# A change to a kernel

A Trainium2 kernel in raw Bass. Each change is traced through the code before it is run; then its result is given, and at the end why.

## The inputs

From the reference program:

~~~python
D_MODEL = 1024
BATCH = 1
SEQ = 256
DEPTH = 1
D_RNN = 1024
RNN_BLOCKS = 16
RNN_BW = D_RNN // RNN_BLOCKS
CONV_W = 4
LRU_C = 8.0
N_HEADS = 16
N_KV = 4
HEAD_DIM = 64
GROUP = N_HEADS // N_KV
WINDOW = 128
BLOCK_Q = 128
Q_DIM = N_HEADS * HEAD_DIM
KV_DIM = N_KV * HEAD_DIM
N_EXPERTS = 32
TOP_K = 4
D_FF = 1024
SWIGLU_LIMIT = 7.0
SWIGLU_ALPHA = 1.702
MOE_BLOCK = 128
EPS = 1e-6
SPLITS = (D_RNN, D_RNN, Q_DIM, KV_DIM, KV_DIM, D_MODEL, D_MODEL)
D_IN = sum(SPLITS)
DEPTH_2 = 2
N_MIXERS = 2
N_CONV_LAYERS = (DEPTH_2 + 1) // 2
N_ATTN_LAYERS = DEPTH_2 // 2
D_FF_2 = 2816
CONV_WIDTH = 3
N_HEADS_2 = D_MODEL // HEAD_DIM
DILATION_GROUPS = ((128, 1), (512, 4), (2048, 16))
N_GROUPS = len(DILATION_GROUPS)
BLOCK = 128
N_BUCKETS = 32
MAX_EXACT = N_BUCKETS // 2
MAX_DISTANCE = 2048
RMS_EPS = 1e-6
NEG_INF = -1e30
_drawn_inputs = setup_inputs
def setup_inputs(seed=0):
    out = dict(first_inputs(seed))
    for name, value in second_inputs(seed + 1).items():
        if name != "x":
            out[name + "_2"] = value
    return out
def setup_inputs(seed=0):
    import zlib
    import numpy as np
    out = dict(_drawn_inputs(seed))
    spreads = {}
    factors = {'norm_post_ffn': 2.717,
     'rg_b_a': 8.0,
     'rg_b_x': 5.773,
     'moe_b1': 5.608,
     'moe_b2': 6.661,
     'attn_q_gain_2': 8.0,
     'attn_k_gain_2': 8.0,
     'norm_ffn2_2': 2.806,
     'rel_bias_2': 2.982}
    for name, (base, spread) in spreads.items():
        noise = np.random.default_rng([zlib.crc32(name.encode()), seed]).standard_normal(out[name].shape)
        drawn = base * np.exp(spread * noise) if base else spread * noise
        out[name] = __import__('jax').numpy.asarray(drawn.astype(out[name].dtype))
    for name, factor in factors.items():
        out[name] = (out[name] * factor).astype(out[name].dtype)
    return out
~~~

## The kernel

This version passes the check below. Parts that the changes do not touch are left out, as marked.

~~~python
import math
from contextlib import contextmanager
import numpy as np
import concourse.bass as bass
from concourse import mybir
P = 128
D = 1024
S = 256
DC = D // P
TT = S // P
KV = 4
HEADS = 16
HD = 64
# ... lines 14 to 20 left out
N_GROUPS = 3
# ... lines 22 to 37 left out
def constants():
# ... lines 39 to 41 left out
    before = np.triu(np.ones((P, P), f), 1)
# ... lines 43 to 58 left out
class Steps:
    def __init__(self, eng, sem):
        self.eng, self.sem, self.n = eng, sem, 0
        self.k = 0
# ... lines 63 to 66 left out
    def wait(self):
        self.eng.wait_ge(self.sem, self.n)
# ... lines 69 to 72 left out
    def loop(self, start, end, per):
        base, k = self.n, self.k
        with self.eng.Fori(start, end) as i:
            self.n = base + (i - start) * per
            yield i
        assert self.k - k == per, (self.k - k, per)
        self.n = base + (end - start) * per
class Unit:
# ... lines 81 to 88 stand in the diff
        for pair in range(self.T // 2):
            for k0 in range(0, self.kc, DC):
                for t in (2 * pair, 2 * pair + 1):
                    u = Unit(n, t, k0, min(DC, self.kc - k0), k0 == 0, k0 + DC >= self.kc)
                    self.units.append(u)
                    if u.last:
                        self.end[t] = n + 1
                    n += 1
        self.N = n - n0
def block_program(nc, A, out, phases="ABCD"):
    f32, f32r, i32, u32 = mybir.dt.float32, mybir.dt.float32r, mybir.dt.int32, mybir.dt.uint32
    ALU, ACT, AX = mybir.AluOpType, mybir.ActivationFunctionType, mybir.AxisListType
    ds = bass.ds
    top = nc.sbuf_usable_end
    KB = 1024
    class Region:
        def __init__(self, offset):
            self.o = offset
        def __call__(self, name, free, dt=f32):
            n = (int(np.prod(free)) * 4 + 31) // 32 * 32
            assert self.o + n <= top, (name, self.o + n, top)
            t = nc.alloc_sbuf_tensor_at(name, [P] + list(free), dt, offset=self.o)
            self.o += n
            return t
    r0 = Region((nc.sbuf_base + 63) // 64 * 64)
    PRM = r0("PRM", [NPAR])
    SM = r0("SM", [4 * P])
    IDENT, FLIP, BEFORE, SLOT = (SM[:, i * P:(i + 1) * P] for i in range(4))
# ... lines 117 to 127 left out
    STAT = r0("STAT", [8, 2])
# ... lines 129 to 137 left out
    spare0 = r0.o
# ... lines 139 to 141 left out
    hn0 = r0.o
    HN = r0("HN", [2, DC, S], f32r)
    HNH, HNL = HN[:, 0], HN[:, 1]
    work0 = r0.o
    PS = nc.alloc_psum_tensor("PS", [P, 8 * 512], f32)
    bank = [PS[:, b * 512:(b + 1) * 512] for b in range(8)]
    bias_rows = nc.dram_tensor("bias_rows", [N_GROUPS, HEADS, 384], f32, kind="Internal").ap()
    made = {}
    def sem(name):
        if name not in made:
            made[name] = nc.alloc_semaphore(name)
        return made[name]
    raw_loaded = [sem(f"raw_loaded{s}") for s in range(4)]
    hi_done, lo_done = sem("hi_done"), sem("lo_done")
    mm_done, half_out, evacuated = sem("mm_done"), sem("half_out"), sem("evacuated")
    def cols(w, where=lambda pair: 2 * P * pair):
        v = w.rearrange("(k p) n -> p k n", p=P)
        def src(pair, k0, kc):
            c = where(pair)
# ... lines 161 to 166 stand in the diff
                   Layer("wor", 8, cols(A["w_o_rnn"][0])),
                   Layer("woa", 8, cols(A["w_o_attn"][0])),
                   Layer("wout", 8, cols(A["w_out"][0]))]
    def ffn_layers(tag, w_in, w_out):
        return [Layer(f"gate{tag}", FC, cols(w_in)),
                Layer(f"up{tag}", FC, cols(w_in, lambda pair: FF2 + 2 * P * pair)),
                Layer(f"down{tag}", DC, cols(w_out), FC)]
    if "C" in phases:
        layers += ffn_layers("1_0", A["ffn1_w_in_2"][0], A["ffn1_w_out_2"][0])
        w = A["conv_w_in_2"][0]
        layers += [Layer("conv_cu", 16, cols(w, lambda pair: D + pair % 2 * D + 2 * P * (pair // 2))),
                   Layer("conv_b", 8, cols(w)),
                   Layer("conv_out", 8, cols(A["conv_w_out_2"][0]))]
        layers += ffn_layers("2_0", A["ffn2_w_in_2"][0], A["ffn2_w_out_2"][0])
# ... lines 181 to 196 stand in the diff
    SLOTS_W = 4
    stops = sorted({by_name[x].n0 for x in fresh if by_name[x].n0} | {n})
    ADA_PAIRS = 24
    ADA_FIRST = 8
    w_ada = A["w_ada"][0].rearrange("(k p) n -> p k n", p=P)
# ... lines 202 to 212 left out
    def load_stream(sp, G0, G1):
        for G in range(G0, G1):
# ... lines 215 to 223 left out
            else:
                L, u = unit[i]
                sp.dma_start(RAW[G % 4][:, 0:u.kc, :], L.src(u.tile // 2, u.k0, u.kc)).then_inc(raw_loaded[G % 4], 16)
    def raw_slot(kind, i):
        return place_of[kind, i] % 4
    def wait_raw(eng, kind, i):
        G = place_of[kind, i]
        eng.wait_ge(raw_loaded[G % 4], 16 * (G // 4 + 1))
    def split_tile(half, n):
        kc = unit[n][1].kc
# ... lines 234 to 237 left out
    def hi_tile(act, n):
        wait_raw(act, "unit", n // 2 * 2)
        if n >= SLOTS_W:
            before = n - SLOTS_W
            act.wait_ge(mm_done, before // 2 * 2 + 2 if unit[before][0].tok else before + 1)
        act_f(split_tile(0, n), raw_tile(n), ACT.Copy).then_inc(hi_done, 1)
    def lo_tile(dve, n):
        dve.wait_ge(hi_done, n + 1)
        vec.tensor_tensor(split_tile(1, n), raw_tile(n), split_tile(0, n).bitcast(f32), ALU.subtract).then_inc(lo_done, 1)
    def first_splits(eng, L, make):
        for n in range(L.n0, L.n0 + SLOTS_W):
            make(eng, n)
    def run_layer(eng, L, make, work, behind=None):
        stop = min(x for x in stops if x > L.n0)
# ... lines 252 to 274 stand in the diff
                hi, lo = split_tile(0, u.n), split_tile(1, u.n)
                nc.tensor.matmul(both, hi[:, k, :], x2[:, :, kx, :], start=start, stop=False)
                ins = nc.tensor.matmul(half, lo[:, k, :], x2[:, 0, kx, :], start=False, stop=stop)
            else:
                tt, s = u.n % 2, u.n % SLOTS_W // 2 * 2
                w2 = WS[:, :, :].rearrange("p t (s k n) -> p t s k n", s=SLOTS_W, k=DC)[:, :, s:s + 2, k, :]
                both = both.rearrange("p (t s n) -> p t s n", t=2, s=2)
                half = half.rearrange("p (s n) -> p s n", s=2)
                x = slice(tt * P, (tt + 1) * P)
                nc.tensor.matmul(both, x2[:, 0, kx, x], w2, start=start, stop=False)
                ins = nc.tensor.matmul(half, x2[:, 1, kx, x], w2[:, 0], start=False, stop=stop)
            if k == u.kc - 1:
                ins.then_inc(mm_done, 1)
        many, cut = defer
# ... lines 289 to 294 stand in the diff
        if after is not None:
            for t in range(many):
                after(t)
        for u in L.units[many:]:
            for k in range(u.kc):
                chunk_of(u, k)
# ... lines 301 to 309 stand in the diff
    def add_half(dve, L, t, dst, scale=1.0):
        dve.wait_ge(half_out, L.t0 + t + 1)
        if isinstance(scale, float) and scale == 1.0:
            ins = TTN(dst, tile_bank(L, t), dst, ALU.add)
        else:
            ins = STT(dst, tile_bank(L, t), scale, dst, ALU.mult, ALU.add)
        ins.then_inc(evacuated, 1)
    def own_sum(dve, L, t):
        dve.wait_ge(evacuated, L.t0 + t + 1)
# ... lines 319 to 323 left out
    act_f, vec = nc.scalar.activation, nc.vector
    TS, TTN, STT = vec.tensor_scalar, vec.tensor_tensor, vec.scalar_tensor_tensor
# ... lines 326 to 329 left out
    class Feed:
        count = 0
        def __init__(self, gain, base, columns=False):
            self.f, self.gain, self.base = Feed.count, gain, base
            self.h, self.k = Norm.splits, Norm.count
            Feed.count += 1
            Norm.count += 0 if columns else 1
            Norm.splits += 1
        def act_chunk(self, act, c):
            act.wait_ge(sem("added_x"), self.base + c + 1)
            act_f(HNH[:, c, :], XT[:, c, :], ACT.Copy, scale=self.gain(c)).then_inc(sem("hn_hi"), 1)
            if DC * self.f + c >= 4:
                act.wait_ge(sem("sq_summed"), DC * self.f + c - 3)
            act_f(SQ[:, c % 4, :], XT[:, c, :], ACT.Square).then_inc(sem("sq_ready"), 1)
        def dve_chunk(self, dve, c):
            dve.wait_ge(sem("hn_hi"), DC * self.h + c + 1)
            STT(HNL[:, c, :], XT[:, c, :], self.gain(c), HNH[:, c, :].bitcast(f32), ALU.mult, ALU.subtract).then_inc(sem("hn_lo"), 1)
# ... lines 347 to 358 left out
        def pe_mean(self, pe, columns=False):
            pe.wait_ge(sem("sq_summed"), DC * self.f + DC)
            if columns:
                for tt in range(TT):
                    nc.tensor.matmul(bank[7][:, tt:tt + 1], SSUM[:, tt * P:(tt + 1) * P], MEAN[:, 0:1], start=True,
                                     stop=True).then_inc(sem("column_mean"), 1)
            else:
                nc.tensor.matmul(bank[6][:, 0:S], MEAN[:, :], SSUM[:, :], start=True, stop=True).then_inc(sem("mean_done"), 1)
        def act_root(self, act):
            act.wait_ge(sem("mean_done"), self.k + 1)
            act_f(SD[:, :], bank[6][:, 0:S], ACT.Sqrt, bias=EPSC[:, 0:1]).then_inc(sem("root_done"), 1)
# ... lines 370 to 373 left out
    own = {}
# ... lines 375 to 377 left out
    def setup_sp(sp):
        sp.dma_start(PRM[:, :], A["params"]).then_inc(sem("prm_loaded"), 16)
        sp.dma_start(XT[:, :, :], A["xT"]).then_inc(sem("x_loaded"), 16)
        load_stream(sp, 0, 4)
        sp.dma_start(SM[:, :], A["small"]).then_inc(sem("small_loaded"), 16)
        sp.dma_start(SINK[:, 0, :], A["sinks"]).then_inc(sem("sinks_loaded"), 16)
        load_stream(sp, 4, place_of["unit", by_name["gate1_0"].n0])
    def setup_pool(pool):
        nc.gpsimd.memset(MEAN[:, :], 1.0 / D).then_inc(sem("filled"), 1)
# ... lines 387 to 395 left out
    def mixer():
# ... lines 397 to 412 left out
        ES = [ru(f"AES{i}", [S]) for i in range(2)]
# ... lines 414 to 426 left out
        NU = 2 * HEADS
# ... lines 428 to 449 left out
        def act(act):
# ... lines 451 to 476 left out
            def exp(u):
                x, b = u // 2, u % 2
                n = (b + 1) * P
                act.wait_ge(sem("a_max"), u + 1)
                act_f(ES[b][:, 0:n], ES[b][:, 0:n], ACT.Exp, bias=STAT[:, 0, b:b + 1],
                      accum_out=STAT[:, 1, b:b + 1]).then_inc(sem("a_exp"), 1)
                act_f(STAT[:, 2, b:b + 1], SINK[:, 0, x:x + 1], ACT.Exp,
                      bias=STAT[:, 0, b:b + 1]).then_inc(sem("a_sink"), 1)
            def behind(s):
# ... lines 486 to 514 left out
            def work_win(t):
                part = WIN_PART[t]
# ... lines 517 to 552 left out
        def pe(pe):
# ... lines 554 to 591 left out
            def scores(u):
# ... lines 593 to 602 left out
            def turn_keys(u):
                b = u % 2
                pe.wait_ge(sem("a_exp"), u + 1)
                if u == 0:
                    pe.wait_ge(sem("v_ready"), 1)
                else:
                    pe.wait_ge(sem("a_ET"), u)
                for kb in range(b + 1):
                    last = nc.tensor.transpose(bank[6][:, kb * P:(kb + 1) * P], ES[b][:, kb * P:(kb + 1) * P], IDENT)
                last.then_inc(sem("a_T"), 1)
            def weigh(u):
                x, b = u // 2, u % 2
                pe.wait_ge(sem("a_ET"), u + 1)
                if u:
                    pe.wait_ge(sem("a_out"), u)
                for kb in range(b + 1):
                    last = nc.tensor.matmul(bank[7][:, 0:HD], ET[b][:, kb * P:(kb + 1) * P],
                                            VT[:, kb, x // 4 * HD:(x // 4 + 1) * HD], start=kb == 0, stop=kb == b)
                last.then_inc(sem("a_pv"), 1)
            def turn_out(m):
                pe.wait_ge(sem("a_out"), 4 * m + 4)
                if m:
                    pe.wait_ge(sem("ya_lo"), m)
                else:
                    pe.wait_ge(sem("ada_ready"), 3)
                for tt in range(TT):
                    last = nc.tensor.transpose(bank[5][:, tt * P:(tt + 1) * P], OT[:, tt, m * P:(m + 1) * P], IDENT)
                last.then_inc(sem("o_T"), 1)
            def behind(s):
# ... lines 632 to 657 left out
        def dve(dve):
# ... lines 659 to 686 left out
            def take_ada(r0, r1, parts):
                cols = slice(r0 * DC, r1 * DC)
# ... lines 689 to 711 left out
            def peak(u):
# ... lines 713 to 726 left out
            def take_weights(u):
# ... lines 728 to 736 left out
            def out(u):
                x, b = u // 2, u % 2
                dve.wait_ge(sem("a_pv"), u + 1)
                o.wait()
                TS(OT[:, b, x * HD:(x + 1) * HD], bank[7][:, 0:HD], STAT[:, 4, b:b + 1], None, ALU.mult).then_inc(sem("a_out"), 1)
            def behind(s):
# ... lines 743 to 853 left out
    rs = Region(small_at)
# ... lines 855 to 863 left out
    GSC = rs("GSC", [8])
# ... lines 865 to 870 left out
    class Blocks:
        def __init__(self, eng, name):
            self.eng, self.reg = eng, eng.alloc_register(f"blocks_{name}")
            eng.reg_mov(self.reg, 1)
# ... lines 875 to 907 left out
    def experts():
# ... lines 909 to 920 left out
        def act(act):
# ... lines 922 to 932 left out
            for tt in range(TT):
                act.wait_ge(sem("top_ready"), tt + 1)
                act_f(EXV[:, tt, :], TOPV[:, tt, 0:TOPK], ACT.Exp, bias=GSC[:, tt:tt + 1],
                      accum_out=GSC[:, 2 + tt:3 + tt]).then_inc(sem("top_exp"), 1)
# ... lines 937 to 962 left out
            for tt in range(TT):
                act_f(H2F[:, 4 * tt:4 * tt + 4, :], ACC[:, tt, :].rearrange("p (a s) -> p a s", a=4), ACT.Square,
                      accum_out=STAT[:, 5, tt:tt + 1]).then_inc(sem("ff_sq"), 1)
# ... lines 966 to 1063 left out
        def dve(dve):
# ... lines 1065 to 1077 left out
            for tt in range(TT):
# ... lines 1079 to 1082 left out
                for k in range(TOPK):
                    first = k == 0
# ... lines 1085 to 1165 left out
    class Update:
        def __init__(self, L, DX, then, scale=1.0, rooted=True):
            self.L, self.DX, self.then, self.scale, self.rooted, self.base = L, DX, then, scale, rooted, updates["chunks"]
            updates["chunks"] += DC
        def act(self, act):
            def work(t):
                take_half(act, self.L, t, self.DX[:, t, :], scale=self.scale)
                if self.then is not None:
                    self.then.act_chunk(act, t)
            run_layer(act, self.L, hi_tile, work)
        def dve(self, dve):
            def work(t):
                d = self.DX[:, t, :]
                add_half(dve, self.L, t, d, self.scale)
                own_sum(dve, self.L, t)
                if self.rooted:
                    own["dve"].link(TTN(d, d, RS[:, :], ALU.mult))
                TTN(XT[:, t, :], XT[:, t, :], d, ALU.add).then_inc(sem("added_x"), 1)
                if self.then is not None:
                    self.then.dve_chunk(dve, t)
            run_layer(dve, self.L, lo_tile, work)
        def pe(self, pe, x2, feed=None):
            products(pe, self.L, x2, feed=feed)
    ffn_count = [0]
    OPENING = (3, 6)
    def ffn(tag, norm, make_then):
        rg = Region(work0)
# ... lines 1193 to 1196 left out
        DX = rg(f"DX{tag}", [DC, S])
        gate, up, down = (by_name[f"{x}{tag}"] for x in ("gate", "up", "down"))
        then = make_then()
        update = Update(down, DX, then, 0.5)
        turn = ffn_count[0]
# ... lines 1202 to 1228 left out
        def pe(pe):
            products(pe, gate, HN, feed=norm.wait_chunk, after=lambda t: norm.pe_mean(pe) if t == 0 else None, defer=OPENING)
            products(pe, up, HN)
            update.pe(pe, MI, feed=lambda pe, k: pe.wait_ge(sem("mid_done"), turn * FC + k + 1))
        def dve(dve):
            def work_gate(t):
# ... lines 1235 to 1238 left out
                TTN(GATE[:, t, :], GATE[:, t, :], RS[:, :], ALU.mult).then_inc(sem("rooted"), 1)
            def lower_mid(t):
                dve.wait_ge(sem("mid_hi"), turn * FC + t + 1)
                TTN(MIL[:, t, :], GATE[:, t, :], MIH[:, t, :].bitcast(f32), ALU.subtract).then_inc(sem("mid_done"), 1)
            def work_up(t):
                add_half(dve, up, t, UP[:, t % 4, :])
                own_sum(dve, up, t)
                dve.wait_ge(sem("gated"), turn * FC + t + 1)
                TTN(GATE[:, t, :], GATE[:, t, :], UP[:, t % 4, :], ALU.mult).then_inc(sem("mid_mult"), 1)
# ... lines 1248 to 1254 left out
    def conv_mixer(norm, make_then):
        rg = Region(work0)
# ... lines 1257 to 1262 left out
        DX = rg("DXC", [DC, S])
# ... lines 1264 to 1267 left out
        update = Update(co, DX, then)
        def part(t):
# ... lines 1270 to 1272 left out
        def act(act):
            def tap(m):
                act.wait_ge(sem("cv_in"), m + 1)
                act_f(CT[:, m, :], VP[:, m, 2:S + 2], ACT.Copy, scale=col("conv_w_2", m)).then_inc(sem("cv_tap"), 1)
# ... lines 1277 to 1289 left out
            def round_out(t):
                act.wait_ge(sem("cv_mult"), t + 1)
                act_f(OH[:, t, :], CT[:, t, :], ACT.Copy).then_inc(sem("cv_hi"), 1)
# ... lines 1293 to 1302 left out
        def pe(pe):
            products(pe, cu, HN, feed=norm.wait_chunk, after=lambda t: norm.pe_mean(pe) if t == 0 else None, defer=OPENING)
            products(pe, cb, HN)
            update.pe(pe, OB, feed=lambda pe, k: pe.wait_ge(sem("conv_split"), k + 1))
        def dve(dve):
# ... lines 1308 to 1317 left out
            def work_cu(t):
# ... lines 1319 to 1325 left out
                if is_u:
                    o.link(TTN(C[:, m, :], C[:, m, :], U_[:, m % 4, :], ALU.mult))
                    TTN(VP[:, m, 2:S + 2], C[:, m, :], RS2[:, :], ALU.mult).then_inc(sem("cv_in"), 1)
                if t >= 2:
                    taps_behind(t - 2)
            def lower_out(t):
                dve.wait_ge(sem("cv_hi"), t + 1)
                TTN(OL[:, t, :], CT[:, t, :], OH[:, t, :].bitcast(f32), ALU.subtract).then_inc(sem("conv_split"), 1)
            def work_b(t):
# ... lines 1335 to 1338 left out
                TTN(CT[:, t, :], CT[:, t, :], B[:, t, :], ALU.mult).then_inc(sem("cv_mult"), 1)
                if t:
                    lower_out(t - 1)
            run_layer(dve, cu, lo_tile, work_cu)
            run_layer(dve, cb, lo_tile, work_b)
            lower_out(DC - 1)
            update.dve(dve)
# ... lines 1346 to 1380 stand in the diff
                    for g in range(N_GROUPS):
                        o = (g * HEADS + c * TURN + x) * 384
                        row = flat[o:o + 384]
# ... lines 1384 to 1610 stand in the diff
        if tag in phases:
            steps += [(ffn, (f"1_{row}",), "norm_ffn1_2", row), ((conv_mixer, attention_mixer)[row], (), "norm_mix_2", row),
                      (ffn, (f"2_{row}",), "norm_ffn2_2", row)]
    def feed_of(j, base):
        _, _, gain, row = steps[j]
        return Feed(lambda c: col(gain, row * DC + c), base, columns=steps[j][0] is attention_mixer)
    def run_steps():
        first = feed_of(0, updates["chunks"] - DC)
# ... lines 1619 to 1625 left out
        norm = first
        for j, (step, args, _, _) in enumerate(steps):
# ... lines 1628 to 1632 left out
            norm = made_feeds[0]
# ... lines 1634 to 1646 left out
    with nc.Block() as block:
# ... lines 1648 to 1656 left out
        def _(act):
            own["act"] = Steps(act, sem("act_own"))
# ... lines 1659 to 1661 left out
        def _(dve):
            own["dve"] = Steps(dve, sem("dve_own"))
# ... lines 1664 to 1669 left out
def columns(a):
# ... lines 1671 to 1718 left out
~~~

## The check

Each version is built for the chip and then run in the instruction-level simulator with its race detector on. The run must end, and the outputs must be finite and agree with the reference within bounds. A version can fail by a data race, a semaphore race, a deadlock, NaN or inf, wrong values, a read of memory that it has not written, or a refusal by the build. The simulator fills memory that was never written with NaN and refuses most reads of bytes that still belong to an earlier tile.

## Change 1, to the kernel above

~~~diff
--- before.py
+++ after.py
@@ -81,8 +81,8 @@
     def __init__(self, n, tile, k0, kc, first, last):
         self.n, self.tile, self.k0, self.kc, self.first, self.last = n, tile, k0, kc, first, last
 class Layer:
-    def __init__(self, name, tiles, src, kc=DC, tok=False):
-        self.name, self.T, self.kc, self.src, self.tok = name, tiles, kc, src, tok
+    def __init__(self, name, tiles, src, kc=DC, tok=False, banks=4):
+        self.name, self.T, self.kc, self.src, self.tok, self.banks = name, tiles, kc, src, tok, banks
     def place(self, n0, t0):
         self.n0, self.t0, self.units, self.end = n0, t0, [], {}
         n = n0
@@ -161,6 +161,13 @@
             return v[:, k0:k0 + kc, c:c + 2 * P]
         return src
     WIN_PART = list(range(8)) + list(range(24, 28)) + list(range(16, 24)) + list(range(8, 16)) + list(range(28, 44))
+    TURN = 4
+    TURN_TILES = 18
+    TURN_V = 6
+    def qkv_column(pair):
+        h, p = pair // (TURN_TILES // 2), pair % (TURN_TILES // 2)
+        g, part = (p, 2) if p < N_GROUPS else ((p - N_GROUPS) // 2, (p - N_GROUPS) % 2)
+        return 3 * D * g + part * D + TURN * HD * h
     layers = []
     if "A" in phases:
         layers += [Layer("win", 44, cols(A["w_in"][0], lambda pair: P * WIN_PART[2 * pair])),
@@ -181,16 +188,17 @@
     if "D" in phases:
         layers += ffn_layers("1_1", A["ffn1_w_in_2"][1], A["ffn1_w_out_2"][1])
         qkv = A["attn_w_qkv_2"][0]
-        layers += [Layer("qk", 48, cols(qkv, lambda pair: 3 * D * (pair // 8) + 2 * P * (pair % 8)), tok=True),
-                   Layer("v", 24, cols(qkv, lambda pair: 3 * D * (pair // 4) + 2 * D + 2 * P * (pair % 4)), tok=True),
-                   Layer("attn_out", 8, cols(A["attn_w_out_2"][0]))]
+        layers += [Layer("qkv", 72, cols(qkv, lambda pair: qkv_column(pair)), tok=True, banks=3),
+                   Layer("attn_out", 8, cols(A["attn_w_out_2"][0]), banks=3)]
         layers += ffn_layers("2_1", A["ffn2_w_in_2"][1], A["ffn2_w_out_2"][1])
     fresh = {layers[0].name} if layers else set()
     if "B" in phases and "C" in phases:
         fresh.add("gate1_0")
     n = t = 0
+    before_banks = 4
     for L in layers:
         L.place(n, t)
+        L.fresh_banks, before_banks = L.banks != before_banks, L.banks
         n, t = n + L.N, t + L.T
     by_name = {L.name: L for L in layers}
     unit = [(L, u) for L in layers for u in L.units]
@@ -252,23 +260,30 @@
         for u in L.units:
             if u.last:
                 work(u.tile)
-            if u.n + SLOTS_W < stop:
+            if not L.tok and u.n + SLOTS_W < stop:
+                make(eng, u.n + SLOTS_W)
+            elif L.tok and u.n % 2:
+                make(eng, u.n + SLOTS_W - 1)
                 make(eng, u.n + SLOTS_W)
             if u.last and behind is not None:
                 behind(u.tile)
-    def products(pe, L, x2, feed=None, after=None, defer=(0, 0)):
+    def dense_bank(L, t):
+        return bank[(L.t0 + t) % 4] if L.banks == 4 else bank[t % L.banks]
+    def products(pe, L, x2, feed=None, after=None, defer=(0, 0), between=None):
         fed = set()
         def chunk_of(u, k):
             if k == 0:
                 if not L.tok or u.n % 2 == 0:
                     pe.wait_ge(lo_done, u.n + (2 if L.tok else 1))
-                if u.first and L.t0 + u.tile >= 4:
-                    pe.wait_ge(evacuated, L.t0 + u.tile - 3)
+                if u.first and u.tile < L.banks and L.fresh_banks:
+                    pe.wait_ge(evacuated, L.t0)
+                elif u.first and L.t0 + u.tile >= L.banks:
+                    pe.wait_ge(evacuated, L.t0 + u.tile - L.banks + 1)
             kx = u.k0 + k
             if feed is not None and kx not in fed:
                 feed(pe, kx)
                 fed.add(kx)
-            both = bank[(L.t0 + u.tile) % 4][:, :]
+            both = dense_bank(L, u.tile)[:, :]
             half = both[:, 0:S]
             start, stop = u.first and k == 0, u.last and k == u.kc - 1
             if not L.tok:
@@ -289,6 +304,8 @@
         for u in L.units[:many]:
             for k in range(cut):
                 chunk_of(u, k)
+            if between is not None:
+                between(u.tile)
         for k in range(cut, DC):
             for u in L.units[:many]:
                 chunk_of(u, k)
@@ -301,9 +318,9 @@
             if after is not None and u.last:
                 after(u.tile)
     def tile_bank(L, t):
-        return bank[(L.t0 + t) % 4][:, 0:S]
+        return dense_bank(L, t)[:, 0:S]
     def tile_half(L, t):
-        return bank[(L.t0 + t) % 4][:, S:2 * S]
+        return dense_bank(L, t)[:, S:2 * S]
     def take_half(act, L, t, dst, func=ACT.Copy, **scaling):
         act.wait_ge(mm_done, L.end[t])
         act_f(dst, tile_half(L, t), func, **scaling).then_inc(half_out, 1)
@@ -1346,35 +1363,33 @@
         phase(pool=pool, act=act, pe=pe, dve=dve)
     def attention_mixer(norm, make_then):
         rg = Region(work0)
-        QK = rg("QK", [2 * N_GROUPS, DC, S])
-        VV = rg("VV", [N_GROUPS, TT, D])
-        stage = rg.o
+        QK = rg("QK", [2, 2 * N_GROUPS, 2, S])
+        VV = rg("VV", [2, N_GROUPS * TT, TURN * HD])
         QRAW = [rg(f"QRAW{i}", [S]) for i in range(4)]
         QSQ = [rg(f"QSQ{i}", [S]) for i in range(2)]
         QNR = [rg(f"QNR{i}", [S]) for i in range(4)]
         QST = rg("QST", [4, 4])
-        rh = Region(hn0)
-        QS = [rh(f"QS{i}", [N_GROUPS, S]) for i in range(2)]
-        KS = [rh(f"KS{i}", [N_GROUPS, S]) for i in range(2)]
-        assert rh.o <= work0
-        rs = Region(stage)
-        ES = [rs(f"ES{i}", [N_GROUPS * S]) for i in range(2)]
-        ETX = [rs(f"ETX{i}", [N_GROUPS * S]) for i in range(2)]
+        ES = [rg(f"ES{i}", [N_GROUPS * S]) for i in range(2)]
+        ETX = [rg(f"ETX{i}", [N_GROUPS * S]) for i in range(2)]
+        OXB = rg("OXB", [2, DC, S], f32r)
+        OXH, OXL = OXB[:, 0], OXB[:, 1]
+        DX = rg("DXT", [DC, S])
         UB = [Region(ub0 + i * 3 * KB)(f"UB{i}", [N_GROUPS, S]) for i in range(4)]
         OTB = [Region(spare0 + (5 + 4 * i) * KB)(f"OT{i}", [D]) for i in range(2)]
-        ORD = Region(spare0 + 13 * KB)("ORD", [2 * N_GROUPS, P])
-        OX = Region(work0)("OX", [DC, S])
-        OXB = Region(work0 + 8 * KB)("OXB", [2, DC, S], f32r)
-        OXH, OXL = OXB[:, 0], OXB[:, 1]
-        DX = Region(work0 + 24 * KB)("DXT", [DC, S])
-        qk, vl, ao = (by_name[x] for x in ("qk", "v", "attn_out"))
+        qkv, ao = by_name["qkv"], by_name["attn_out"]
         then = make_then()
         update = Update(ao, DX, then, rooted=False)
-        TURN = 4
         NU = 2 * TURN
+        TURNS = HEADS // TURN
+        STEPS_AT = {3: (0,), 4: (1, 2), 5: (3,), 6: (4, 5), 7: (6,), 8: (7, 8, 9)}
+        OUT_AT = {11: 0, 13: 1}
+        def score_bank(n):
+            return PS[:, 3 * 512:3 * 512 + N_GROUPS * n]
+        def turn_bank(n):
+            return PS[:, 5 * 512:5 * 512 + N_GROUPS * n]
         def pool(pool):
             flat = bias_rows.rearrange("g h j -> (g h j)")
-            for c in range(HEADS // TURN):
+            for c in range(TURNS):
                 for x in range(TURN):
                     if c:
                         pool.wait_ge(sem("b_biased"), (c - 1) * NU + 2 * x + 2)
@@ -1384,227 +1399,254 @@
                         src = bass.AP(tensor=row.tensor, offset=row.offset, ap=[[1, P], [1, S]])
                         pool.dma_start(UB[x][:, g, :], src).then_inc(sem(f"ub_loaded{x}"), 16)
             then.pool(pool)
-        def place(t):
-            return t // 8, t % 8 // 2, t % 2
-        def v_chunk(t):
-            g, m, tt = place(t)
-            return VV[:, g, tt, m * S:(m + 1) * S]
+        def query(t):
+            if not 0 <= t < qkv.T or t % TURN_TILES < TURN_V:
+                return None
+            return t // TURN_TILES * (TURN_TILES - TURN_V) + t % TURN_TILES - TURN_V
+        def query_place(n):
+            return n // 12, n % 12 // 2, n % 2
         def token_root(t):
             return RSC[:, 1, t % 2:t % 2 + 1]
+        def v_chunk(t):
+            return VV[:, t // TURN_TILES % 2, t % TURN_TILES, :]
         def act(act):
-            o = own["act"]
-            def root(t):
-                act.wait_ge(sem("q_summed"), t + 1)
-                st = QST[:, t % 4, :]
+            def root(n):
+                act.wait_ge(sem("q_summed"), n + 1)
+                st = QST[:, n % 4, :]
                 act_f(st, st, ACT.Sqrt, scale=1.0 / HD, bias=EPSC[:, 0:1]).then_inc(sem("q_root"), 1)
-            def take(t):
-                act.wait_ge(sem("q_T"), t + 1)
-                i, m, tt = place(t)
-                act_f(QK[:, i, 2 * m:2 * m + 2, tt * P:(tt + 1) * P],
-                      bank[4 + t % 2][:, 0:S].rearrange("p (c n) -> p c n", c=2),
+            def take(n):
+                act.wait_ge(sem("q_T"), n + 1)
+                h, i, tt = query_place(n)
+                act_f(QK[:, h % 2, i, :, tt * P:(tt + 1) * P],
+                      bank[5 + n % 2][:, 0:S].rearrange("p (c n) -> p c n", c=2),
                       ACT.Copy, scale=QKG[:, i:i + 1]).then_inc(sem("q_taken"), 1)
-            def square(t):
-                act.wait_ge(evacuated, qk.t0 + t + 1)
-                act_f(QSQ[t % 2][:, :], QRAW[t % 4][:, :], ACT.Square).then_inc(sem("q_sq"), 1)
-            def behind(t):
-                if 1 <= t <= qk.T:
-                    square(t - 1)
-                if 2 <= t <= qk.T + 1:
-                    root(t - 2)
-                if 4 <= t <= qk.T + 3:
-                    take(t - 4)
-            def work_qk(t):
+            def square(n, t):
+                act.wait_ge(evacuated, qkv.t0 + t + 1)
+                act_f(QSQ[n % 2][:, :], QRAW[n % 4][:, :], ACT.Square).then_inc(sem("q_sq"), 1)
+            def exp(c, u):
+                U, b = c * NU + u, u % 2
+                n = N_GROUPS * (b + 1) * P
+                act.wait_ge(sem("b_max"), U + 1)
+                act_f(ES[b][:, 0:n], ES[b][:, 0:n], ACT.Exp, bias=STAT[:, 0, b:b + 1],
+                      accum_out=STAT[:, 1, b:b + 1]).then_inc(sem("b_exp"), 1)
+            def take_weights(c, u):
+                U, b = c * NU + u, u % 2
+                n = (b + 1) * P
+                act.wait_ge(sem("b_T"), U + 1)
+                if U >= 2:
+                    act.wait_ge(sem("b_pv"), U - 1)
+                act_f(ETX[b][:, 0:N_GROUPS * n], turn_bank(n), ACT.Copy).then_inc(sem("b_ET"), 1)
+            def step(c, i):
+                if i < NU:
+                    exp(c, i)
+                if 1 <= i <= NU:
+                    take_weights(c, i - 1)
+            def out_high(m):
+                act.wait_ge(sem("x_T"), m + 1)
+                act_f(OXH[:, m, :], bank[7][:, 0:S], ACT.Copy).then_inc(sem("ox_hi"), 1)
+            def before(s):
+                n = query(s - 1)
+                if n is not None:
+                    square(n, s - 1)
+                n = query(s - 2)
+                if n is not None:
+                    root(n)
+            def behind(s):
+                n = query(s - 3)
+                if n is not None:
+                    take(n)
+                c, w = s // TURN_TILES - 1, s % TURN_TILES
+                if 0 <= c < TURNS - 1:
+                    for i in STEPS_AT.get(w, ()):
+                        step(c, i)
+                    if w in OUT_AT:
+                        out_high(2 * c + OUT_AT[w])
+            def work(t):
                 if t == 0:
                     act.wait_ge(sem("column_mean"), TT)
                     act_f(RSC[:, 0, :], bank[7][:, 0:TT], ACT.Sqrt, bias=EPSC[:, 0:1]).then_inc(sem("column_root"), 1)
                     act.wait_ge(sem("column_root"), 2)
-                if t >= 4:
-                    act.wait_ge(sem("q_normed"), t - 3)
-                take_half(act, qk, t, QRAW[t % 4][:, :], scale=token_root(t))
-                behind(t)
-            def work_v(t):
-                take_half(act, vl, t, v_chunk(t), scale=token_root(t))
-                behind(qk.T + t)
+                n = query(t)
+                if n is None:
+                    take_half(act, qkv, t, v_chunk(t), scale=token_root(t))
+                else:
+                    if n >= 4:
+                        act.wait_ge(sem("q_normed"), n - 3)
+                    take_half(act, qkv, t, QRAW[n % 4][:, :], scale=token_root(t))
+                before(t)
             act.wait_ge(sem("gains_ready"), 6)
-            run_layer(act, qk, hi_tile, work_qk)
-            run_layer(act, vl, hi_tile, work_v)
-            with act.Fori(0, HEADS // TURN) as c:
-                for u in range(NU):
-                    b = u % 2
-                    n = N_GROUPS * (b + 1) * P
-                    act.wait_ge(sem("b_max"), c * NU + (u + 1))
-                    act_f(ES[b][:, 0:n], ES[b][:, 0:n], ACT.Exp, bias=STAT[:, 0, b:b + 1],
-                          accum_out=STAT[:, 1, b:b + 1]).then_inc(sem("b_exp"), 1)
-                    if b:
-                        act.wait_ge(sem("b_T"), c * NU + (u + 1))
-                        act_f(ETX[b][:, 512:768], bank[5][:, 0:2 * P], ACT.Copy).then_inc(sem("b_ET_act"), 1)
-            for m in range(4):
-                act.wait_ge(sem("x_T"), m + 1)
-                act_f(OX[:, 2 * m:2 * m + 2, :], bank[m][:, :].rearrange("p (a n) -> p a n", a=2), ACT.Copy).then_inc(sem("x_full"), 1)
-            act.wait_ge(sem("x_full"), 4)
-            act_f(OXH[:, :, :], OX[:, :, :], ACT.Copy).then_inc(sem("ox_hi"), 1)
+            run_layer(act, qkv, hi_tile, work, behind)
+            for s in range(qkv.T, qkv.T + 3):
+                before(s)
+                behind(s)
+            for i in range(NU + 2):
+                step(TURNS - 1, i)
+            for m in (DC - 2, DC - 1):
+                out_high(m)
             update.act(act)
         def pe(pe):
-            def transposes(t):
-                pe.wait_ge(sem("q_normed"), t + 1)
-                if t >= 2:
-                    pe.wait_ge(sem("q_taken"), t - 1)
+            def transposes(n):
+                pe.wait_ge(sem("q_normed"), n + 1)
+                if n >= 2:
+                    pe.wait_ge(sem("q_taken"), n - 1)
+                if n >= 24:
+                    pe.wait_ge(sem("b_ET"), (n // 12 - 1) * NU)
                 for c in range(2):
-                    last = nc.tensor.matmul(bank[4 + t % 2][:, c * P:(c + 1) * P], QNR[t % 4][:, c * P:(c + 1) * P],
-                                            ORD[:, t // 8, :], start=True, stop=True)
+                    last = nc.tensor.matmul(bank[5 + n % 2][:, c * P:(c + 1) * P], QNR[n % 4][:, c * P:(c + 1) * P],
+                                            (FLIP, IDENT)[query_place(n)[1] % 2], start=True, stop=True)
                 last.then_inc(sem("q_T"), 1)
-            def behind_qk(t):
-                if t == 0:
-                    norm.pe_mean(pe, columns=True)
-                if t >= 3:
-                    transposes(t - 3)
-            pe.wait_ge(sem("order_ready"), 2 * N_GROUPS)
-            products(pe, qk, HN, feed=norm.wait_chunk, after=behind_qk, defer=OPENING)
-            products(pe, vl, HN, after=lambda t: transposes(qk.T - 3 + t) if t < 3 else None)
-            pe.wait_ge(evacuated, vl.t0 + vl.T)
             def scores(c, u):
-                x, b = u // 2, u % 2
+                U, x, b = c * NU + u, u // 2, u % 2
                 n = (b + 1) * P
                 h = slice(64 * (x % 2), 64 * (x % 2) + 64)
-                if u % 4 == 0:
-                    pe.wait_ge(sem("b_staged"), c * 2 + (u // 4 + 1))
+                pe.wait_ge(sem("q_taken"), 12 * (c + 1))
+                if U:
+                    pe.wait_ge(sem("b_biased"), U)
                 for g in range(N_GROUPS):
-                    o = PS[:, b * 1024 + g * n:b * 1024 + (g + 1) * n]
-                    last = nc.tensor.matmul(o, QS[u // 4][h, g, b * P:(b + 1) * P], KS[u // 4][h, g, 0:n], start=True, stop=True)
+                    last = nc.tensor.matmul(score_bank(n)[:, g * n:(g + 1) * n], QK[h, c % 2, 2 * g, x // 2, b * P:(b + 1) * P],
+                                            QK[h, c % 2, 2 * g + 1, x // 2, 0:n], start=True, stop=True)
                 last.then_inc(sem("b_scores"), 1)
             def turn_keys(c, u):
-                b = u % 2
-                pe.wait_ge(sem("b_exp"), c * NU + (u + 1))
+                U, b = c * NU + u, u % 2
+                pe.wait_ge(sem("b_exp"), U + 1)
+                if U:
+                    pe.wait_ge(sem("b_ET"), U)
                 for j in range(N_GROUPS * (b + 1)):
-                    last = nc.tensor.transpose(PS[:, 2048 + j * P:2048 + (j + 1) * P], ES[b][:, j * P:(j + 1) * P], IDENT)
+                    last = nc.tensor.transpose(turn_bank(S)[:, j * P:(j + 1) * P],
+                                               ES[b][:, j * P:(j + 1) * P], IDENT)
                 last.then_inc(sem("b_T"), 1)
-            def weigh(c, u, ahead):
-                x, b = u // 2, u % 2
+            def weigh(c, u):
+                U, x, b = c * NU + u, u // 2, u % 2
                 nk = b + 1
-                pe.wait_ge(sem("b_ET"), c * NU + (u + 1))
-                if b:
-                    pe.wait_ge(sem("b_ET_act"), c * TURN + (x + 1))
-                if ahead is not None:
-                    turn_keys(*ahead)
+                pe.wait_ge(sem("b_ET"), U + 1)
+                pe.wait_ge(evacuated, qkv.t0 + c * TURN_TILES + TURN_V)
+                if U:
+                    pe.wait_ge(sem("b_out"), U)
                 for j in range(N_GROUPS * nk):
                     g, kb = j // nk, j % nk
-                    last = nc.tensor.matmul(bank[6 + b][:, 0:HD], ETX[b][:, j * P:(j + 1) * P],
-                                            VV[:, g, kb, ds(c * (TURN * HD) + x * HD, HD)], start=j == 0,
+                    last = nc.tensor.matmul(bank[7][:, 0:HD], ETX[b][:, j * P:(j + 1) * P],
+                                            VV[:, c % 2, 2 * g + kb, x * HD:(x + 1) * HD], start=j == 0,
                                             stop=j == N_GROUPS * nk - 1)
                 last.then_inc(sem("b_pv"), 1)
-            def turn(c, last):
-                for u in range(NU):
-                    if not (last and u >= NU - 2):
-                        scores(c + (u + 2) // NU, (u + 2) % NU)
-                    weigh(c, u, None if last and u == NU - 1 else (c + (u + 1) // NU, (u + 1) % NU))
-            scores(0, 0)
-            scores(0, 1)
-            turn_keys(0, 0)
-            with pe.Fori(0, HEADS // TURN - 1) as c:
-                turn(c, False)
-            turn(HEADS // TURN - 1, True)
-            pe.wait_ge(sem("b_out"), 2 * HEADS)
-            for m in range(4):
-                for c in range(2):
-                    for tt in range(TT):
-                        last = nc.tensor.matmul(bank[m][:, c * S + tt * P:c * S + (tt + 1) * P],
-                                                OTB[tt][:, (2 * m + c) * P:(2 * m + c + 1) * P], FLIP, start=True, stop=True)
+            def step(c, i):
+                if i < NU:
+                    scores(c, i)
+                if 1 <= i <= NU:
+                    turn_keys(c, i - 1)
+                if i >= 2:
+                    weigh(c, i - 2)
+            def turn_out(m):
+                pe.wait_ge(sem("b_out"), (m // 2 + 1) * NU)
+                if m:
+                    pe.wait_ge(sem("ox_lo"), m)
+                for tt in range(TT):
+                    last = nc.tensor.matmul(bank[7][:, tt * P:(tt + 1) * P], OTB[tt][:, m * P:(m + 1) * P], FLIP,
+                                            start=True, stop=True)
                 last.then_inc(sem("x_T"), 1)
-            pe.wait_ge(sem("x_full"), 4)
-            pe.wait_ge(sem("ox_lo"), 1)
-            update.pe(pe, OXB)
+            def behind(s):
+                if s == 0:
+                    norm.pe_mean(pe, columns=True)
+                n = query(s - 3)
+                if n is not None:
+                    transposes(n)
+                c, w = s // TURN_TILES - 1, s % TURN_TILES
+                if 0 <= c < TURNS - 1:
+                    for i in STEPS_AT.get(w, ()):
+                        step(c, i)
+                    if w in OUT_AT:
+                        turn_out(2 * c + OUT_AT[w])
+            def last_turn(t):
+                behind(qkv.T + t)
+                if t == 2:
+                    for i in range(NU + 2):
+                        step(TURNS - 1, i)
+                    for m in (DC - 2, DC - 1):
+                        turn_out(m)
+            products(pe, qkv, HN, feed=norm.wait_chunk, after=behind, defer=OPENING)
+            products(pe, ao, OXB, feed=lambda pe, k: pe.wait_ge(sem("ox_lo"), k + 1), defer=(3, DC - 2), between=last_turn)
         def dve(dve):
             o = own["dve"]
             g0 = COL["attn_q_gain_2"]
             for g in range(N_GROUPS):
                 TS(QKG[:, 2 * g:2 * g + 1], PRM[:, g0 + g:g0 + g + 1], HD ** -0.5, None, ALU.mult).then_inc(sem("gains_ready"), 1)
                 vec.tensor_copy(QKG[:, 2 * g + 1:2 * g + 2], PRM[:, g0 + 3 + g:g0 + 4 + g]).then_inc(sem("gains_ready"), 1)
-            for i in range(2 * N_GROUPS):
-                vec.tensor_copy(ORD[:, i, :], (FLIP, IDENT)[i % 2]).then_inc(sem("order_ready"), 1)
-            def normalise(t):
-                dve.wait_ge(sem("q_root"), t + 1)
-                st = QST[:, t % 4, :]
+            def normalise(n):
+                dve.wait_ge(sem("q_root"), n + 1)
+                st = QST[:, n % 4, :]
                 vec.reciprocal(st, st).then_inc(sem("q_recip"), 1)
-                dve.wait_ge(sem("q_recip"), t + 1)
-                if t >= 4:
-                    dve.wait_ge(sem("q_T"), t - 3)
-                TTN(QNR[t % 4][:, :].rearrange("p (h d) -> p h d", h=4), QRAW[t % 4][:, :].rearrange("p (h d) -> p h d", h=4),
+                dve.wait_ge(sem("q_recip"), n + 1)
+                if n >= 4:
+                    dve.wait_ge(sem("q_T"), n - 3)
+                TTN(QNR[n % 4][:, :].rearrange("p (h d) -> p h d", h=4), QRAW[n % 4][:, :].rearrange("p (h d) -> p h d", h=4),
                     st.rearrange("p (h a) -> p h a", a=1).to_broadcast([P, 4, HD]), ALU.mult).then_inc(sem("q_normed"), 1)
-            def sum_squares(t):
-                dve.wait_ge(sem("q_sq"), t + 1)
-                vec.tensor_reduce(QST[:, t % 4, :], QSQ[t % 2][:, :].rearrange("p (h d) -> p h d", h=4), AX.X,
+            def sum_squares(n):
+                dve.wait_ge(sem("q_sq"), n + 1)
+                vec.tensor_reduce(QST[:, n % 4, :], QSQ[n % 2][:, :].rearrange("p (h d) -> p h d", h=4), AX.X,
                                   ALU.add).then_inc(sem("q_summed"), 1)
-            def behind(t):
-                if 1 <= t <= qk.T:
-                    sum_squares(t - 1)
-                if 2 <= t <= qk.T + 1:
-                    normalise(t - 2)
-            def work_qk(t):
+            def peak(c, u):
+                U, x, b = c * NU + u, u // 2, u % 2
+                n = (b + 1) * P
+                e = ES[b][:, 0:N_GROUPS * n]
+                dve.wait_ge(sem("b_scores"), U + 1)
+                if U >= 2:
+                    dve.wait_ge(sem("b_T"), U - 1)
+                if b == 0:
+                    dve.wait_ge(sem(f"ub_loaded{x}"), c * 48 + 48)
+                TTN(e.rearrange("p (g n) -> p g n", g=N_GROUPS), score_bank(n).rearrange("p (g n) -> p g n", g=N_GROUPS),
+                    UB[x][:, :, S - n:S], ALU.add).then_inc(sem("b_biased"), 1)
+                dve.wait_ge(sem("b_biased"), U + 1)
+                vec.tensor_reduce(STAT[:, 0, b:b + 1], e, AX.X, ALU.max, negate=True).then_inc(sem("b_max"), 1)
+            def invert(c, u):
+                dve.wait_ge(sem("b_exp"), c * NU + u + 1)
+                if c * NU + u >= 2:
+                    dve.wait_ge(sem("b_out"), c * NU + u - 1)
+                vec.reciprocal(STAT[:, 4, u % 2:u % 2 + 1], STAT[:, 1, u % 2:u % 2 + 1]).then_inc(sem("b_recip"), 1)
+            def out(c, u):
+                U, x, b = c * NU + u, u // 2, u % 2
+                dve.wait_ge(sem("b_recip"), U + 1)
+                dve.wait_ge(sem("b_pv"), U + 1)
+                y = (c * TURN + x) * HD
+                TS(OTB[b][:, y:y + HD], bank[7][:, 0:HD], STAT[:, 4, b:b + 1], None, ALU.mult).then_inc(sem("b_out"), 1)
+            def step(c, i):
+                if i < NU:
+                    peak(c, i)
+                if 1 <= i <= NU:
+                    invert(c, i - 1)
+                if i >= 2:
+                    out(c, i - 2)
+            def out_low(m):
+                dve.wait_ge(sem("ox_hi"), m + 1)
+                TTN(OXL[:, m, :], bank[7][:, 0:S], OXH[:, m, :].bitcast(f32), ALU.subtract).then_inc(sem("ox_lo"), 1)
+            def before(s):
+                n = query(s - 1)
+                if n is not None:
+                    sum_squares(n)
+                n = query(s - 2)
+                if n is not None:
+                    normalise(n)
+            def behind(s):
+                c, w = s // TURN_TILES - 1, s % TURN_TILES
+                if 0 <= c < TURNS - 1:
+                    for i in STEPS_AT.get(w, ()):
+                        step(c, i)
+                    if w in OUT_AT:
+                        out_low(2 * c + OUT_AT[w])
+            def work(t):
                 if t == 0:
                     dve.wait_ge(sem("column_root"), 1)
                     vec.reciprocal(RSC[:, 1, :], RSC[:, 0, :]).then_inc(sem("column_root"), 1)
                     dve.wait_ge(sem("column_root"), 2)
-                add_half(dve, qk, t, QRAW[t % 4][:, :], token_root(t))
-                behind(t)
-            def work_v(t):
-                add_half(dve, vl, t, v_chunk(t), token_root(t))
-                behind(qk.T + t)
-            run_layer(dve, qk, lo_tile, work_qk)
-            run_layer(dve, vl, lo_tile, work_v)
-            dve.wait_ge(evacuated, vl.t0 + vl.T)
-            dve.wait_ge(sem("q_taken"), qk.T)
-            def stage_pair(c, y):
-                vec.tensor_copy(QS[y][:, :, :], qk_pair(c * 2 + y, 0))
-                vec.tensor_copy(KS[y][:, :, :], qk_pair(c * 2 + y, 1)).then_inc(sem("b_staged"), 1)
-            def peak(c, u):
-                x, b = u // 2, u % 2
-                n = (b + 1) * P
-                e = ES[b][:, 0:N_GROUPS * n]
-                dve.wait_ge(sem("b_scores"), c * NU + (u + 1))
-                if b == 0:
-                    dve.wait_ge(sem(f"ub_loaded{x}"), c * 48 + 48)
-                TTN(e.rearrange("p (g n) -> p g n", g=N_GROUPS),
-                    PS[:, b * 1024:b * 1024 + N_GROUPS * n].rearrange("p (g n) -> p g n", g=N_GROUPS),
-                    UB[x][:, :, S - n:S], ALU.add).then_inc(sem("b_biased"), 1)
-                dve.wait_ge(sem("b_biased"), c * NU + (u + 1))
-                vec.tensor_reduce(STAT[:, 0, b:b + 1], e, AX.X, ALU.max, negate=True).then_inc(sem("b_max"), 1)
-            def take_weights(c, u):
-                b = u % 2
-                dve.wait_ge(sem("b_T"), c * NU + (u + 1))
-                n = 512 if b else N_GROUPS * P
-                vec.tensor_copy(ETX[b][:, 0:n], bank[4][:, 0:n]).then_inc(sem("b_ET"), 1)
-                vec.reciprocal(STAT[:, 4, b:b + 1], STAT[:, 1, b:b + 1]).then_inc(sem("b_recip"), 1)
-            def out(c, u):
-                x, b = u // 2, u % 2
-                dve.wait_ge(sem("b_recip"), c * NU + (u + 1))
-                dve.wait_ge(sem("b_pv"), c * NU + (u + 1))
-                TS(OTB[b][:, ds(c * (TURN * HD) + x * HD, HD)], bank[6 + b][:, 0:HD], STAT[:, 4, b:b + 1], None,
-                   ALU.mult).then_inc(sem("b_out"), 1)
-            def turn(c, last):
-                for u in range(NU):
-                    if not (last and u >= NU - 2):
-                        peak(c + (u + 2) // NU, (u + 2) % NU)
-                    elif u < NU - 1:
-                        dve.wait_ge(sem("b_out"), c * NU + u)
-                    if not (last and u == NU - 1):
-                        take_weights(c + (u + 1) // NU, (u + 1) % NU)
-                    out(c, u)
-                    if u % 4 == 3 and not last:
-                        stage_pair(c + 1, u // 4)
-            stage_pair(0, 0)
-            stage_pair(0, 1)
-            peak(0, 0)
-            peak(0, 1)
-            take_weights(0, 0)
-            with dve.Fori(0, HEADS // TURN - 1) as c:
-                turn(c, False)
-            turn(HEADS // TURN - 1, True)
-            dve.wait_ge(sem("ox_hi"), 1)
-            TTN(OXL[:, :, :], OX[:, :, :], OXH[:, :, :].bitcast(f32), ALU.subtract).then_inc(sem("ox_lo"), 1)
+                n = query(t)
+                add_half(dve, qkv, t, v_chunk(t) if n is None else QRAW[n % 4][:, :], token_root(t))
+                before(t)
+            run_layer(dve, qkv, lo_tile, work, behind)
+            for s in range(qkv.T, qkv.T + 3):
+                before(s)
+            for i in range(NU + 2):
+                step(TURNS - 1, i)
+            for m in (DC - 2, DC - 1):
+                out_low(m)
             update.dve(dve)
-        def qk_pair(c, s):
-            v = QK[:, :, :, :].rearrange("p (g s) c n -> p s g c n", s=2)[:, s]
-            return v[:, :, ds(c, 1), :].rearrange("p g a n -> p g (a n)")
         phase(pool=pool, act=act, pe=pe, dve=dve)
     steps = []
     for row, tag in enumerate("CD"):
~~~

### Trace

1. Hunks in order.
   - `Layer` gains `banks=4`.
   - `TURN`, `TURN_TILES = 18`, `TURN_V = 6` and `qkv_column` are added.
   - Layers `qk` (48 tiles) and `v` (24) become `qkv` (72, `tok`, 3 banks). `attn_out` gets 3 banks, and `fresh_banks` marks a change of bank count.
   - `run_layer` makes tok splits in pairs.
   - `dense_bank`, the `evacuated` waits and `between` change in `products`, `tile_bank` and `tile_half`.
   - `attention_mixer` is rewritten. QK and VV are double-buffered per turn of four heads; QS, KS, OX and ORD go. Scores sit in banks 3-4, turns in 5-6, and values and output turns in 7. The semaphores `b_*`, `q_*`, `ox_*`, `x_T` get new counts, and the Fori loops are unrolled.

2. Column and tile mapping. Pairs 0-2 of a turn are v of g = 0..2; pairs 3-8 are (g, part) = ((p-3)//2, (p-3)%2). `v_chunk` stores at `t % 18` = 2g+tt, and `weigh` reads `2 * g + kb`. `query_place` gives i = n%12//2 = 2g+part, which matches `QKG[:, 2g]` for q, `2g+1` for k, and FLIP for even i. The column `3*D*g + part*D + 256*h` is 256 wide, exactly four heads. Token tile: every earlier layer has an even unit count (44, 8, 22, 24, 16), so `u.n % 2` equals `t % 2`, as `token_root` needs. Consistent.

3. Paired splits: does any unit go unmade or get made twice? The previous layer makes up to n0+3. Unit n0 makes nothing; n0+1 makes n0+4 and n0+5; n0+71 makes n0+74 and n0+75. Then `attn_out` at n0+72 makes n0+76. No gap. `hi_tile(n0+4)` waits `mm_done` n0+2, which `work(n0+1)` has already awaited. For an even tile s+1, PE needs splits made after `work(s-2)`, before `behind(s-2)`, so PE is not held by a later helper. The dropped `stop` test is harmless because layers follow.

4. Three banks. qkv tiles 0-2 wait `evacuated >= t0`, so all earlier four-bank tiles are gone. Tile 3 waits t0+1, freeing bank 0; tile 71 waits t0+69, so tile 68 (bank 2) is read. `attn_out` is not fresh; tile 0 waits t0-2, whose bank 0 was held by qkv tile 69 (69%3 = 0). The next gate is fresh and waits for every `attn_out` tile. `OPENING` opens three units in banks 0-2, so it needs no fourth bank.

5. Space. QK is 24 KiB, VV 12, QRAW+QSQ+QNR 10, QST 64 bytes, ES+ETX 12, OXB 16, DX 8: about 82 KiB from `work0`. The old QK+VV alone were 72, plus 12 for ES and ETX: 84. It fits. HN is no longer overlaid, which matters because qkv reads HN throughout. OTB stays at the same address but is written earlier, from s = 21; what else lies in the spare region is left out. The visible reader of SSUM, `pe_mean`, runs at s = 0.

6. Query pipeline. ACT `before(s)` squares s-1 and roots s-2; DVE `before(s)` sums s-1 and normalises s-2; PE transposes s-3; ACT takes s-3. `root` of s-2 needs DVE's sum in `before(s-1)`, which needs ACT's square in `before(s-1)`. No cycle. QSQ[n%2] is rewritten by `square(n)` one trip after ACT's `root(n-2)` awaited `q_summed`. QRAW reuse awaits `q_normed` n-3, QNR reuse `q_T` n-3. The tail s = 72..74 drains tiles 69-71 on all three engines, and `query` returns None beyond 71.

7. Do query transposes and turned weights meet in banks 5-6? Turn 0 runs at s = 21..26 (w = 3..8), where s-3 falls on v tiles, so no query transpose occurs. The first `scores` waits `q_taken` 12, so ACT has read the last query bank. At s = 27, n = 12 has no `b_ET` wait of its own (`if n >= 24`). Could ACT still be reading bank 5? PE passed `weigh(0, 7)` at w = 8, which waited `b_ET` 8. The same holds for n = 24 after turn 1. The suspicion closes there.

8. Steps inside a turn. PE step i does scores(i), turn_keys(i-1), weigh(i-2). Scores waits `b_biased` U, so banks 3-4 were read. With n = 256 the groups lie at columns 0, 256 and 512, none crossing a bank. `turn_keys` waits `b_exp` U+1 and `b_ET` U; ACT step i-1 issued exp(i-1) and take_weights(i-2). DVE's peak(U) waits `b_T` U-1, which frees ES[b] and, through `b_exp`, STAT[:,0,b]. invert(U-2) precedes peak(U) on DVE, so the next `accum_out` does not overwrite an unread sum. ETX reuse waits `b_pv` U-1. Every wait points to an earlier step or an already issuable instruction. Last step 9: `out(7)` waits `b_pv` from `weigh(7)`, issued by PE in step 9. No hang.

9. Buffer reuse across turns. h = 2 overwrites QK[0]; `take(24)` waits `q_T` 25, from a transpose after turn 0's scores, whose results were already exponentiated. VV[0] is rewritten at t = 36 after `mm_done` of that tile, and PE issued turn 0's `weigh` calls by s = 26. The Trainium skill's TensorE page says matmuls start and complete in program order, so that increment covers the reads. The weigh wait `evacuated >= t0 + 18c + 6` covers the six v tiles.

10. Bank 7. `turn_out(m)` awaits all eight `b_out` of its turn and `ox_lo` m. `weigh(1, 0)` awaits only `b_ET` 9, `b_out` 8 and an old `evacuated` count, not `ox_lo` 2. Can it write while `out_low(1)` reads? `b_ET` 9 follows `b_T` 9, `b_exp` 9, `b_max` 9, which DVE raises in turn 1, after `out_low(1)` at s = 31 in its program. The skill's PSUM page calls VectorE and ScalarE queues strict FIFO. Between the two, DVE also has tile additions and its own `evacuated` waits in `lo`/peak work; for one, peak(1, 0) needs scores whose `q_taken` 24 rests on DVE normalising tile 35, and normalise raises `q_normed` after waiting on its own `q_recip`. ACT's `out_high(1)` is covered by `ox_hi` before `out_low(1)`. Ordered. Turn 0's first weigh follows the column mean, read before DVE's tile additions.

11. `attn_out` with `defer=(3, 6)` and `between=last_turn`. Unit 0 needs `ox_lo` 1..6: turns 0-2 give m = 0..5, the last at s = 67. Units 1 and 2 need qkv fully evacuated, which DVE does inside its `run_layer`, and splits made at units 69 and 71. After units 0, 1, 2 PE transposes tiles 69, 70, 71, then runs turn 3 and m = 6, 7. Chunks 6 and 7 await `ox_lo` 7 and 8. ACT and DVE run tail, steps and outputs in the same order before `update`. The open sums sit in banks 0-2, while the `start=True` writes between touch banks 3-7 only, so their written-bits survive.

12. Operands. Scores read QK partitions 0-63 or 64-127 on both sides, at one start partition. `out_low` and `peak` take a single PSUM input. GpSimd touches no PSUM. QST, OXB and DX are each written before read: DX by `take_half`, OXH by `out_high`. `b_staged`, `x_full`, `order_ready` and `b_ET_act` vanish with both their waits and increments.

13. Weighing: no fault was found. The riskiest access is `weigh(1, 0)` into bank 7 without its own `ox_lo` wait, closed by `pe.wait_ge(sem("b_ET"), U + 1)` through DVE's later `peak`. Remaining doubt is the left-out spare region and load stream. The forecast is a pass.

Verdict before the run: it passes the check (chance of passing: 82 in 100).

### Result

The version passed the check. It also gave the right result on a Trainium2 chip.

## Why change 1 passed

A near version failed with a data race:

~~~text
RaceCondition: Single-core race (core 0)
WRITE(STAT_62) without proper synchronization with prior op READ(STAT_62) which is DVE instruction #2030, but this WRITE is only synchronized with DVE instructions through #2028.
Prior Instruction I-7918 : DVE TensorScalarPtr wait:S[b_pv]>=6 out=[dt.float32@OT1_175_set+128:[[1024, 128], [1, 64]]] in=[dt.float32@PS_set+3584:[[4096, 128], [1, 64]], dt.float32@STAT_62_set+9:[[16, 128], [1, 1]]] op0=AluOpType.mult reverse0=False op1=AluOpType.bypass reverse1=False apply_transpose=False is_tensor_scalar_addr=False is_scalar_tensor_tensor=False is_tensor_tensor_scan=False negate_second_output=False  update:S[b_out]++1
[cut]
~~~

From that version to this one:

~~~diff
--- before.py
+++ after.py
@@ -1490,5 +1490,6 @@
                 if n >= 2:
                     pe.wait_ge(sem("q_taken"), n - 1)
-                pe.wait_ge(sem("b_ET"), max(0, n // 12 - 1) * NU)
+                if n >= 24:
+                    pe.wait_ge(sem("b_ET"), (n // 12 - 1) * NU)
                 for c in range(2):
                     last = nc.tensor.matmul(bank[5 + n % 2][:, c * P:(c + 1) * P], QNR[n % 4][:, c * P:(c + 1) * P],
@@ -1598,4 +1599,6 @@
             def invert(c, u):
                 dve.wait_ge(sem("b_exp"), c * NU + u + 1)
+                if c * NU + u >= 2:
+                    dve.wait_ge(sem("b_out"), c * NU + u - 1)
                 vec.reciprocal(STAT[:, 4, u % 2:u % 2 + 1], STAT[:, 1, u % 2:u % 2 + 1]).then_inc(sem("b_recip"), 1)
             def out(c, u):
~~~

The easiest place to break is `STAT[:, 4, b:b + 1]`, two slots reused every second unit. `out(c, u)` reads the slot as its scalar; `invert` of U+2 rewrites it on the same engine.

On most trips `peak` stands between them, and its wait on its own `b_biased` covers the earlier `out`. At i = 8 `if i < NU` is false, so no `peak` runs. Step 7 ends with `out(5)` and step 8 begins with `invert(7)`.

The new `dve.wait_ge(sem("b_out"), c * NU + u - 1)` asks for 6 there, which `out(5)` supplies.

Without it the near version raced. The message names the read: `S[b_pv]>=6` and `STAT_62_set+9`, which is `out` of U = 5 and slot 4·2+1. The write is likely the reciprocal of `invert(7)`. Its `b_exp` 8 reaches back only to `b_max` 8, likely DVE #2028, with `invert(6)` and then the read #2030 behind it.

The rule comes from the message: program order on DVE does not order this pair; a wait must. The earlier passing kernel had `elif u < NU - 1:` with `dve.wait_ge(sem("b_out"), c * NU + u)` for this tail. The near version was not run on a chip.

The trace in hindsight. The forecast was right. No step decided it: step 8 covered `STAT[:,0,b]` and the sum in `STAT[:,1,b]`, but never asked who protects `STAT[:,4,b]`, and step 13 named bank 7 as riskiest.

Step 10 is false in "its own `evacuated` waits in `lo`/peak work": `lo_tile` waits `hi_done`; `peak` waits `b_scores`, `b_T`, `ub_loaded` and `b_biased`. Its `q_recip` argument still stands.

Step 11 is false in "Units 1 and 2 need qkv fully evacuated": unit 1 waits for 71 of the 72 tiles, and only unit 2 for all 72.

Step 5 is false in "written earlier, from s = 21": at s = 21 DVE runs only step 0, which is `peak` alone; the first `out`, which writes OTB, is in step 2, at w = 4, so s = 22.

The pass settles, for this check, step 5's doubt about the left-out spare region and step 13's about the load stream.

To carry over. When a rewrite moves a software pipeline's tail, walk the last trips for each reused scalar slot: where a skipped stage had supplied the same-engine wait between the old read and the new write, look for an explicit one.
